# A change to a kernel

A Trainium2 kernel in Tile for eight cores. Each change is traced through the code before it is run; then its result is given, and at the end why.

## The inputs

From the reference program:

~~~python
D_MODEL = 1024
BATCH = 1
SEQ = 128
DEPTH = 1
DEC_BATCH = 1
DEC_SEQ = 512
PAST_LEN = 128
GRID_W = 64
HEAD_DIM = 64
ATTN_DIM = D_MODEL // 2
N_HEADS = ATTN_DIM // HEAD_DIM
N_KV = 2
KV_GROUP = N_HEADS // N_KV
KV_DIM = N_KV * HEAD_DIM
CONV_DIM = D_MODEL - ATTN_DIM
CONV_WIDTH = 3
D_FF = -(-(8 * D_MODEL) // (3 * 256)) * 256
IN_DIM = ATTN_DIM + 2 * KV_DIM + 3 * CONV_DIM
ROT_PAIRS = HEAD_DIM // 4
ROPE_THETA = 10000.0
Q_BLOCK = 128
RMS_EPS = 1e-6
kernel_name = "hymba_diffusion_prefix_step"
_drawn_inputs = setup_float32
def setup_float32(seed: int = 0) -> dict:
    key = jax.random.key(0)
    ks = jax.random.split(key, 20)
    f = jnp.float32
    nrm = lambda k, shape, s: jax.random.normal(k, shape, f) * s
    return {
        "x_prompt": nrm(ks[0], (BATCH, SEQ, D_MODEL), 1.0),
        "x_sample": nrm(ks[1], (DEC_BATCH, DEC_SEQ, D_MODEL), 1.0),
        "c": nrm(ks[2], (DEC_BATCH, D_MODEL), 1.0),
        "cache_k": nrm(ks[3], (DEC_BATCH, DEPTH, PAST_LEN, N_KV, HEAD_DIM), 1.0),
        "cache_v": nrm(ks[4], (DEC_BATCH, DEPTH, PAST_LEN, N_KV, HEAD_DIM), 1.0),
        "c_ctx": nrm(ks[5], (D_MODEL,), 1.0),
        "norm_mix": 1.0 + nrm(ks[6], (DEPTH, D_MODEL), 0.02),
        "norm_ffn": 1.0 + nrm(ks[7], (DEPTH, D_MODEL), 0.02),
        "w_ada": nrm(ks[8], (DEPTH, D_MODEL, 6 * D_MODEL), 0.5 * D_MODEL ** -0.5),
        "b_ada": nrm(ks[9], (DEPTH, 6 * D_MODEL), 0.02),
        "w_in": nrm(ks[10], (DEPTH, D_MODEL, IN_DIM), D_MODEL ** -0.5),
        "q_norm": 1.0 + nrm(ks[11], (DEPTH, HEAD_DIM), 0.02),
        "k_norm": 1.0 + nrm(ks[12], (DEPTH, HEAD_DIM), 0.02),
        "conv_w": nrm(ks[13], (DEPTH, CONV_WIDTH, CONV_DIM), CONV_WIDTH ** -0.5),
        "attn_out_norm": 1.0 + nrm(ks[14], (DEPTH, ATTN_DIM), 0.02),
        "conv_out_norm": 1.0 + nrm(ks[15], (DEPTH, CONV_DIM), 0.02),
        "w_out": nrm(ks[16], (DEPTH, D_MODEL, D_MODEL), D_MODEL ** -0.5),
        "w_gate_up": nrm(ks[17], (DEPTH, D_MODEL, 2 * D_FF), D_MODEL ** -0.5),
        "w_down": nrm(ks[18], (DEPTH, D_FF, D_MODEL), D_FF ** -0.5),
    }
def setup_float32(seed=0):
    import zlib
    import numpy as np
    out = dict(_drawn_inputs(seed))
    spreads = {}
    factors = {'norm_mix': 2.856,
     'norm_ffn': 8.0,
     'q_norm': 8.0,
     'k_norm': 3.159,
     'attn_out_norm': 8.0,
     'conv_out_norm': 8.0}
    for name, (base, spread) in spreads.items():
        noise = np.random.default_rng([zlib.crc32(name.encode()), seed]).standard_normal(out[name].shape)
        drawn = base * np.exp(spread * noise) if base else spread * noise
        out[name] = __import__('jax').numpy.asarray(drawn.astype(out[name].dtype))
    for name, factor in factors.items():
        out[name] = (out[name] * factor).astype(out[name].dtype)
    return out
def setup_inputs():
    return {k: jnp.asarray(v).astype(jnp.bfloat16) for k, v in setup_float32(0).items()}
~~~

## The kernel

This version passes the check below.

~~~python
import numpy as np
import ml_dtypes
import concourse.bass as bass
from concourse import mybir
BF = mybir.dt.bfloat16
F32 = mybir.dt.float32
AF = mybir.ActivationFunctionType
OP = mybir.AluOpType
AX = mybir.AxisListType
EPS = 1e-6
R8 = ("core_a", "core_b", "hbm")
def input_shard_spec():
    return {
        "x_prompt": (None, R8, None),
        "c": (None, R8),
        "c_ctx": (R8,),
        "w_ada": (None, R8, None),
        "w_down": (None, R8, None),
        "conv_w": (None, None, R8),
        "cache_k": (None, None, None, "core_a", None),
        "cache_v": (None, None, None, "core_a", None),
    }
def _rope():
    inv = 1.0 / (10000.0 ** (np.arange(16, dtype=np.float32) / np.float32(16)))
    pos = np.arange(512)
    row = (pos // 64).astype(np.float32)
    col = (pos % 64).astype(np.float32)
    ang = np.stack([row[:, None] * inv, col[:, None] * inv], axis=1).astype(np.float32)
    c, s = np.cos(ang), np.sin(ang)
    C = np.stack([c, c], axis=2).reshape(4, 128, 64).transpose(1, 0, 2)
    S = np.stack([-s, s], axis=2).reshape(4, 128, 64).transpose(1, 0, 2)
    return np.ascontiguousarray(np.stack([C, S], axis=1)).reshape(128, 512).astype(np.float32)
ID, BD, ON, SEL = 0, 128, 256, 384
NCONST = SEL + 64
def _consts():
    t = np.zeros((128, NCONST), np.float32)
    t[:, ID:ID + 128] = np.eye(128)
    t[:64, BD:BD + 64] = 1.0 / 512
    t[64:, BD + 64:BD + 128] = 1.0 / 512
    t[:, ON:ON + 128] = 1.0 / 1024
    for g in range(2):
        for p in range(128):
            t[p, SEL + g * 32 + g * 16 + p % 16] = 1.0
    return t.astype(ml_dtypes.bfloat16)
FT = [(0, 128), (128, 128), (256, 96)]
GRP = [(0, 0, 16), (1, 16, 32), (1, 48, 32)]
def kernel(tc, ins, outs):
    nc = tc.nc
    V, A, P, T, SY = nc.vector, nc.scalar, nc.gpsimd, nc.tensor, nc.sync
    d_const = nc.inline_tensor(_consts(), name="cst")
    d_rope = nc.inline_tensor(_rope(), name="ropet")
    with tc.sbuf_pool(name="sb", bufs=1) as sb, tc.psum_pool(name="ps", bufs=1) as pp:
        def t_(shape, name, dt=BF, tag=None):
            return sb.tile(shape, dt, name=name, tag=tag or name)
        def ps(shape, bank, dt=F32):
            return pp.tile(shape, dt, name=f"ps{bank}", tag=f"b{bank}")
        m1a = t_([128, 8, 32], "m1a", F32)
        m2a = t_([128, 8, 64], "m2a", F32)
        mg = [t_([128, 8, w], f"mg{i}") for i, w in enumerate((32, 48))]
        h2a = [t_([128, 8, 8, w], f"h2a{i}") for i, w in enumerate((32, 48))]
        h2r = [h2a[1][:, :, :, 32:48], h2a[0][:], h2a[1][:, :, :, 0:32]]
        rv = [t_([128, w // 16, 1024], f"rv{i}") for i, (_, _, w) in enumerate(GRP)]
        gall = t_([96, 8, 1024], "gall")
        hX = [t_([128, 8, 4, 80], f"hX{i}") for i in range(2)]
        shared = [m1a, m2a, *hX, *mg, *h2a, *rv, gall]
        with tc.collective(replica_groups=[list(range(8))], shared_outs=[s[:] for s in shared],
                           sems=20) as cc, tc.manual_schedule():
            sems = list(cc.sems)
            def send(dst, src, **kw):
                s = sems.pop(0)
                n = cc.remote_dma_broadcast_einops(dst, src, remote_sem=s, **kw)
                return lambda: cc.wait_inc(s, n, acquire=[dst])
            ct = t_([128, 2], "ct")
            cst = t_([128, NCONST], "cstt")
            vec = t_([56, 128], "vec")
            vec2 = t_([19, 128], "vec2")
            with nc.allow_non_contiguous_dma(reason="tiny column loads"):
                A.dma_start(out=ct[:, 0:1], in_=ins["c_ctx"][:].unsqueeze(1))
                A.dma_start(out=ct[:, 1:2], in_=ins["c"][0, :].unsqueeze(1))
            wa = t_([128, 2048], "wa", tag="sh1")
            xo = t_([80, 1024], "xo")
            SY.dma_start(out=wa[:], in_=ins["w_ada"][0, :, 0:2048])
            A.dma_start(out=cst[:], in_=d_const[:])
            SY.dma_start(out=vec[0:48, :], in_=ins["b_ada"][0].rearrange("(a b) -> a b", b=128))
            SY.dma_start(out=vec[48:56, :], in_=ins["norm_mix"][0].rearrange("(a b) -> a b", b=128))
            A.preload_act_table_set("natural_log_exp_and_others")
            SY.dma_start(out=xo[0:16, :], in_=ins["x_prompt"][0])
            pid = SY.partition_id()
            grp = pid // 4
            for h in range(2):
                SY.dma_start(out=xo[16 + 32 * h:48 + 32 * h, :], in_=ins["x_sample"][0, bass.ds(pid * 32 + 256 * h, 32), :])
            win = ins["w_in"][0].rearrange("(k p) n -> p k n", p=128)
            wqkv = t_([128, 8, 3, 64], "wqkv")
            wkvo = t_([128, 8, 2, 64], "wkvo")
            wc = t_([128, 8, 3, 64], "wc")
            rtab = t_([128, 2, 4, 64], "rtab", F32)
            gk = t_([128, 2, 64], "gk")
            ck = t_([128, 64], "ck")
            vaug = t_([128, 6, 128], "vaug")
            wa2 = t_([128, 4096], "wa2")
            wo = t_([128, 8, 1024], "wo")
            wgu = t_([128, 8, 2, 352], "wgu")
            wg_d = ins["w_gate_up"][0].rearrange("(k p) n -> p k n", p=128)
            wd = t_([128, 3, 1024], "wd")
            kTa = t_([128, 6, 128], "kTa")
            qTa = t_([128, 5, 128], "qTa")
            def loads_0():
                SY.dma_start(out=wqkv[:, :, 0, :], in_=win[:, :, bass.ds(pid * 64, 64)])
                SY.dma_start(out=wqkv[:, :, 1, :], in_=win[:, :, bass.ds(grp * 64 + 512, 64)])
            def loads_0b():
                SY.dma_start(out=wqkv[:, :, 2, :], in_=win[:, :, bass.ds(grp * 64 + 640, 64)])
                for t in range(3):
                    SY.dma_start(out=wc[:, :, t, :], in_=win[:, :, bass.ds(pid * 64 + (768 + 512 * t), 64)])
            def loads_1():
                SY.dma_start(out=rtab[:], in_=d_rope[:].rearrange("a (b c d) -> a b c d", b=2, c=4))
                SY.dma_start(out=gk[:, 0, :], in_=ins["q_norm"][0].partition_broadcast(128))
                SY.dma_start(out=gk[:, 1, :], in_=ins["k_norm"][0].partition_broadcast(128))
                SY.dma_start(out=ck[:], in_=ins["cache_k"][0, 0, :, 0, :])
                for q in range(2):
                    SY.dma_start(out=wkvo[:, :, q, :], in_=win[:, :, bass.ds(grp * -64 + (576 + 128 * q), 64)])
                SY.dma_start(out=vaug[:, 4, 0:64], in_=ins["cache_v"][0, 0, :, 0, :])
                for q in range(2):
                    SY.dma_start(out=wa2[:, q * 2048:2048 + q * 2048], in_=ins["w_ada"][0, :, 2048 + q * 2048:4096 + q * 2048])
                SY.dma_start(out=vec2[0:8, :], in_=ins["norm_ffn"][0].rearrange("(a b) -> a b", b=128))
                SY.dma_start(out=vec2[8:16, 0:64], in_=ins["attn_out_norm"][0].rearrange("(a b) -> a b", b=64))
                SY.dma_start(out=vec2[8:16, 64:128], in_=ins["conv_out_norm"][0].rearrange("(a b) -> a b", b=64))
                SY.dma_start(out=vec2[16:19, 0:64], in_=ins["conv_w"][0])
                SY.dma_start(out=vec2[16:19, 64:128], in_=ins["conv_w"][0])
                SY.dma_start(out=wo[0:64], in_=ins["w_out"][0, 0:512, :].rearrange("(r p) n -> p r n", p=64))
                SY.dma_start(out=wo[64:128], in_=ins["w_out"][0, 512:1024, :].rearrange("(r p) n -> p r n", p=64))
            def loads_2():
                for t in range(2):
                    SY.dma_start(out=wgu[:, :, t, :], in_=wg_d[:, :, bass.ds(pid * 352 + 2816 * t, 352)])
            def loads_3():
                for f, (o, n) in enumerate(FT):
                    SY.dma_start(out=wd[0:n, f, :], in_=ins["w_down"][0, o:o + n, :])
            eps = t_([128, 1], "eps", F32)
            V.memset(eps[:], EPS)
            warm = t_([128, 512], "warm")
            V.memset(warm[:], 0.0)
            V.memset(vaug[:], 1.0)
            V.memset(kTa[64:128], 0.0)
            V.memset(qTa[64:128], 0.0)
            ident = cst[:, ID:ID + 128]
            def keep_warm(n, bank):
                pt = ps([128, 512], bank)
                for _ in range(n):
                    T.matmul(pt[:], warm[:, 0:128], warm[:], start=True, stop=True)
            def rsqrt(out, src, tmp, scale=1.0):
                A.activation(tmp, src, AF.Ln, scale=scale, bias=eps[0:src.shape[0], :])
                A.activation(out, tmp, AF.Exp, scale=-0.5)
            keep_warm(10, 0)
            e1 = t_([128, 2], "e1", F32)
            A.activation(e1[:], ct[:], AF.Exp, scale=-1.0)
            V.tensor_scalar(e1[:], e1[:], 1.0, None, OP.add)
            V.reciprocal(e1[:], e1[:])
            cf = t_([128, 2], "cf", F32)
            V.tensor_tensor(cf[:], e1[:], ct[:], OP.mult)
            cs = t_([128, 2, 2], "cs")
            V.tensor_copy(cs[:, 0, :], cf[:])
            V.tensor_tensor(cs[:, 1, :], cf[:], cs[:, 0, :], OP.subtract)
            vT = t_([128, 56], "vT", F32)
            b8 = t_([128, 48], "b8", F32)
            nm = vT[:, 48:56]
            def ada_bias():
                pvt = ps([128, 56], 7, BF)
                T.transpose(pvt[:], vec[:], cst[0:56, ID:ID + 56])
                V.tensor_copy(vT[:], pvt[:])
                V.tensor_scalar(b8[:], vT[:, 0:48], 0.125, None, OP.mult)
                for o in (8, 32):
                    V.tensor_scalar(b8[:, o:o + 8], b8[:, o:o + 8], 0.125, None, OP.add)
            def ada_send(c0, n, recv, name, w, bank, gate=None):
                pt = ps([128, n, 4], bank)
                for j in range(n):
                    T.matmul(pt[:, j, :], w[:, j * 128:(j + 1) * 128], cs[:].rearrange("p a b -> p (a b)"), start=True, stop=True)
                if c0 == 0:
                    ada_bias()
                part = t_([128, n, 2], name + "p", F32)
                V.tensor_tensor(part[:], pt[:, :, 0:2], b8[:, c0:c0 + n].unsqueeze(2).to_broadcast([128, n, 2]), OP.add)
                V.tensor_tensor(part[:], pt[:, :, 2:4], part[:], OP.add)
                if gate is not None:
                    V.tensor_copy(gate, part[0:1, 0, 0:1])
                return send(recv[:], part[:].rearrange("p a b -> p (a b)"), repeat="R p c -> S p R c")
            def ada_recv(wait, n, recv, name):
                wait()
                m = t_([128, n, 2], name, F32)
                V.tensor_reduce(m[:].rearrange("p a b -> p (a b)"), recv[:].rearrange("p r c -> p c r"), AX.X, OP.add)
                return m
            loads_0()
            w1 = ada_send(0, 16, m1a, "m1", wa, 6, gate=wqkv[0:1, 0, 2, 0:1])
            loads_0b()
            ssx = t_([80, 1], "ssx", F32)
            rx = t_([80, 2], "rx", F32)
            dgf = t_([80, 80], "dgf", F32)
            dg = t_([80, 2, 80], "dg")
            jk = t_([80, 1024], "jk", tag="tcs")
            A.activation(jk[:], xo[:], AF.Square, accum_out=ssx[:])
            rsqrt(rx[:, 0:1], ssx[:], rx[:, 1:2], scale=1.0 / 1024)
            V.tensor_scalar(dgf[:], cst[0:80, ID:ID + 80], rx[:, 0:1], None, OP.mult)
            V.tensor_copy(dg[:, 0, :], dgf[:])
            V.tensor_tensor(dg[:, 1, :], dgf[:], dg[:, 0, :], OP.subtract)
            xtp = [ps([128, 2, 80], (6, 7, 3, 5)[q]) for q in range(4)]
            for k in range(8):
                for t in range(2):
                    T.matmul(xtp[k // 2][:, k % 2, :], xo[:, k * 128:(k + 1) * 128], dg[:, t, :], start=(t == 0), stop=(t == 1))
            xT = t_([128, 8, 80], "xT")
            pt = ps([128, 8, 80], 4, BF)
            for k in range(8):
                T.transpose(pt[:, k, :], xo[:, k * 128:(k + 1) * 128], cst[0:80, ID:ID + 80])
            keep_warm(7, 0)
            m1 = ada_recv(w1, 16, m1a, "m1")
            sh1 = m1[:, 0:8, :]
            a1 = t_([128, 8, 2], "a1", F32)
            V.tensor_tensor(a1[:], m1[:, 8:16, :], nm.unsqueeze(2).to_broadcast([128, 8, 2]), OP.mult)
            hown = t_([128, 8, 80], "hown")
            wx = []
            for q in range(2):
                for b in range(2):
                    for kk in range(2):
                        k = 4 * q + 2 * b + kk
                        src = xtp[2 * q + b][:, kk, :]
                        for c, sl in ((1, slice(16, 80)), (0, slice(0, 16))):
                            if b:
                                A.activation(hown[:, k, sl], src[:, sl], AF.Identity, bias=sh1[:, k, c:c + 1], scale=a1[:, k, c:c + 1])
                            else:
                                V.tensor_scalar(hown[:, k, sl], src[:, sl], a1[:, k, c:c + 1], sh1[:, k, c:c + 1], OP.mult, OP.add)
                wx.append(send(hX[q][:], hown[:, 4 * q:4 * q + 4, :], repeat="R p k t -> S p R k t"))
            V.tensor_copy(rtab[0:1, 0, 0, 0:1], hown[0:1, 7, 0:1])
            loads_1()
            loads_2()
            loads_3()
            V.tensor_copy(xT[:], pt[:])
            hP = t_([128, 8, 128], "hP")
            hS = t_([128, 8, 512], "hS")
            def relayout(k):
                q, kk = k // 4, k % 4
                A.copy(hP[:, k, :].rearrange("p (r u) -> p r u", r=8), hX[q][:, :, kk, 0:16])
                V.tensor_copy(hS[:, k, :].rearrange("p (g r u) -> p r g u", g=2, r=8),
                              hX[q][:, :, kk, 16:80].rearrange("p r (g u) -> p r g u", g=2))
            for q in range(2):
                wx[q]()
                for kk in range(4):
                    relayout(4 * q + kk)
            pP = ps([128, 448], 0)
            pcA = ps([128, 512], 3)
            pU = ps([128, 320], 4)
            gkf = t_([128, 2, 64], "gkf", F32)
            P.tensor_scalar(gkf[:, 0, :], gk[:, 0, :], 0.125, None, OP.mult)
            P.tensor_copy(gkf[:, 1, :], gk[:, 1, :])
            gks = t_([128, 2, 64], "gks", F32)
            def half(ap, h):
                r = ap.rearrange("p t (a h i) -> p t a h i", a=2, h=2)
                return r[:, :, :, h, :]
            for h in range(2):
                P.tensor_copy(half(gks[:], h), half(gkf[:], 1 - h))
            CT = t_([128, 4, 2, 64], "CT", F32)
            ST = t_([128, 4, 2, 64], "ST", F32)
            for t in range(2):
                P.tensor_tensor(CT[:, :, t, :], rtab[:, 0], gkf[:, t, :].unsqueeze(1).to_broadcast([128, 4, 64]), OP.mult)
                P.tensor_tensor(ST[:, :, t, :], rtab[:, 1], gks[:, t, :].unsqueeze(1).to_broadcast([128, 4, 64]), OP.mult)
            pq = pp.tile([128, 4, 256], F32, name="pq", tag="b12")
            catA = [t_([128, 8, w], f"catA{i}") for i, w in enumerate((32, 48))]
            catT = [catA[1][:, :, 32:48], catA[0][:], catA[1][:, :, 0:32]]
            def conv_z(n, gcs, u, name):
                z = t_([128, n + 2], name + "z", F32)
                V.memset(z[64:128, 0:1], 0.0)
                V.memset(z[64:128, n + 1:n + 2], 0.0)
                q = n // 2
                for h in range(2):
                    V.tensor_tensor(z[64:128, 1 + q * h:1 + q * h + q], gcs[64:128, q * h:q * h + q], u[64 * h:64 * h + 64, :], OP.mult)
                y = t_([128, n], name + "y", F32)
                A.activation(y[64:128, :], z[64:128, 1:n + 1], AF.Copy, scale=vT2[64:128, 17:18])
                return z, y
            def conv_y(zy, o, n, gb, dst):
                z, y = zy
                ys = y[64:128, o:o + n]
                V.scalar_tensor_tensor(ys, z[64:128, o:o + n], vT2[64:128, 16:17], ys, OP.mult, OP.add)
                V.scalar_tensor_tensor(ys, z[64:128, o + 2:o + n + 2], vT2[64:128, 18:19], ys, OP.mult, OP.add)
                V.tensor_tensor(dst[64:128], ys.rearrange("p (s u) -> p s u", s=8), gb.rearrange("p (s u) -> p s u", s=8), OP.mult)
            for k in range(8):
                w3 = wqkv[:, k].rearrange("p a b -> p (a b)")
                T.matmul(pP[:, 0:192], hP[:, k, :], w3, start=(k == 0), stop=(k == 7), skip_group_check=True)
                for j in range(4):
                    T.matmul(pq[:, j, 0:192], hS[:, k, j * 128:(j + 1) * 128], w3,
                             start=(k == 0 and j % 2 == 0), stop=(k == 7), skip_group_check=True)
                wgg = wc[:, k, 0:2, :].rearrange("p a b -> p (a b)")
                T.matmul(pcA[:], wgg, hS[:, k, :], start=(k == 0), stop=(k == 7), skip_group_check=True)
                T.matmul(pP[:, 192:320], wgg, hP[:, k, :], start=False, stop=(k == 7), skip_group_check=True)
            vT2 = t_([128, 19], "vT2", F32)
            for k in range(8):
                for h in range(2):
                    T.matmul(pU[64 * h:64 * h + 64, 0:256], wc[:, k, 2, :], hS[:, k, h * 256:(h + 1) * 256],
                             start=(k == 0), stop=(k == 7), skip_group_check=True)
            for k in range(8):
                for h in range(2):
                    T.matmul(pU[64 * h:64 * h + 64, 256:320], wc[:, k, 2, :], hP[:, k, h * 64:(h + 1) * 64],
                             start=False, stop=(k == 7), skip_group_check=True)
            for k in range(8):
                T.matmul(pP[:, 320:448], hP[:, k, :], wkvo[:, k].rearrange("p a b -> p (a b)"),
                         start=False, stop=(k == 7), skip_group_check=True)
            nf = vT2[:, 0:8]
            sqs = t_([128, 4, 2, 64], "sqs", F32)
            ss = t_([128, 2, 4], "ss", F32)
            rr = t_([128, 2, 2, 4], "rr", F32)
            tcs = t_([128, 2, 4, 64], "tcs", F32)
            tss = t_([128, 2, 4, 64], "tss", F32)
            qkr = t_([128, 2, 4, 64], "qkr")
            pqv = pq[:].rearrange("p t (a c) -> p t a c", a=4)
            pkt = ps([64, 6, 128], 6, BF)
            pqt_ = ps([128, 700], 7, BF)
            pqt = pqt_[0:64, 0:640].rearrange("p (a b) -> p a b", a=5)
            pqv2 = pqt_[:, 640:659]
            pdum = ps([128, 512], 5)
            def dummy(n):
                for _ in range(n):
                    T.matmul(pdum[:, 128:512], warm[:, 0:128], warm[:, 0:384], start=True, stop=True)
            dummy(4)
            T.transpose(pkt[:, 4, :], ck[:], ident)
            sqp = t_([128, 3, 64], "sqp", F32)
            ssp = t_([128, 3], "ssp", F32)
            rrp = t_([128, 2, 3], "rrp", F32)
            qkp = t_([128, 2, 64], "qkp")
            kvo = t_([128, 2, 2, 64], "kvo")
            def rope1(a, sl):
                V.tensor_tensor(tcs[:, a, sl], pqv[:, sl, a, :], CT[:, sl, a, :], OP.mult)
                for h in range(2):
                    V.tensor_tensor(half(tss[:, a, sl], h), half(pqv[:, sl, a, :], 1 - h), half(ST[:, sl, a, :], h), OP.mult)
                V.tensor_tensor(tcs[:, a, sl], tcs[:, a, sl], tss[:, a, sl], OP.add)
            def rope2(a, sl):
                n = sl.stop - sl.start
                V.tensor_tensor(qkr[:, a, sl], tcs[:, a, sl], rr[:, 0, a, sl].unsqueeze(2).to_broadcast([128, n, 64]), OP.mult)
            lo, hi = slice(0, 2), slice(2, 4)
            gcs = t_([128, 512], "csg", F32)
            gps = t_([128, 128], "gps", F32)
            A.activation(sqs[:, :, 1, :], pqv[:, :, 1, :], AF.Square)
            V.tensor_tensor(tcs[:, 1], pqv[:, :, 1, :], CT[:, :, 1, :], OP.mult)
            V.tensor_reduce(ss[:, 1, :], sqs[:, :, 1, :], AX.X, OP.add)
            A.activation(sqs[:, :, 0, :], pqv[:, :, 0, :], AF.Square)
            rsqrt(rr[:, 0, 1], ss[:, 1], rr[:, 1, 1], scale=1.0 / 64)
            for h in range(2):
                V.tensor_tensor(half(tss[:, 1], h), half(pqv[:, :, 1, :], 1 - h), half(ST[:, :, 1, :], h), OP.mult)
            V.tensor_tensor(tcs[:, 1], tcs[:, 1], tss[:, 1], OP.add)
            A.copy(gcs[64:128, :], pcA[64:128, :])
            A.copy(vaug[:, 0:4, 0:64], pqv[:, :, 2, :])
            rope2(1, slice(0, 4))
            for j in range(4):
                T.transpose(pkt[:, j, :], qkr[:, 1, j, :], ident)
            V.tensor_reduce(ss[:, 0, :], sqs[:, :, 0, :], AX.X, OP.add)
            rsqrt(rr[:, 0, 0], ss[:, 0], rr[:, 1, 0], scale=1.0 / 64)
            A.copy(kTa[0:64, 0:5, :], pkt[:, 0:5, :])
            for j in range(32):
                T.matmul(pdum[:, j * 4:j * 4 + 4], wa2[:, j * 128:(j + 1) * 128], cs[:].rearrange("p a b -> p (a b)"), start=True, stop=True)
            dummy(3)
            rope1(0, lo)
            rope2(0, lo)
            for j in range(2):
                T.transpose(pqt[:, j, :], qkr[:, 0, j, :], ident)
            A.copy(qTa[0:64, 0:2, :], pqt[:, 0:2, :])
            dummy(2)
            A.activation(sqp[:, 0:2, :].rearrange("p a b -> p (a b)"), pP[:, 0:128], AF.Square)
            rope1(0, hi)
            rope2(0, hi)
            part2 = t_([128, 32, 2], "m2p", F32)
            pd4 = pdum[:, 0:128].rearrange("p (n c) -> p n c", c=4)
            V.tensor_tensor(part2[:], pd4[:, :, 0:2], b8[:, 16:48].unsqueeze(2).to_broadcast([128, 32, 2]), OP.add)
            V.tensor_tensor(part2[:], pd4[:, :, 2:4], part2[:], OP.add)
            w2 = send(m2a[:], part2[:].rearrange("p a b -> p (a b)"), repeat="R p c -> S p R c")
            V.tensor_reduce(ssp[:, 0:2], sqp[:, 0:2], AX.X, OP.add)
            A.copy(gps[64:128, :], pP[64:128, 192:320])
            rsqrt(rrp[:, 0, 0:2], ssp[:, 0:2], rrp[:, 1, 0:2], scale=1.0 / 64)
            sc = ps([128, 4, 128], 5)
            s01 = pp.tile([128, 2, 512], F32, name="s01", tag="b12")
            nmj = t_([128, 2, 4], "nmj", F32)
            nmx = t_([128, 5], "nmx")
            pTj = t_([128, 2, 5, 256], "pTj")
            rec = t_([64, 2, 2, 256], "rec", F32)
            s2 = ps([128, 512], 6)
            s3 = ps([128, 512], 7)
            sj = [s01[:, 0, :], s01[:, 1, :], s2[:], s3[:]]
            def scores(j):
                T.matmul(sj[j], qTa[:, j, :], kTa[:, 0:4, :].rearrange("p a b -> p (a b)"), start=True, stop=True)
            def scores_c(j):
                T.matmul(sc[:, j, :], qTa[:, j, :], kTa[:, 4, :], start=True, stop=True, skip_group_check=True)
            def max_s(j):
                V.tensor_reduce(nmj[:, 0, j:j + 1], sj[j], AX.X, OP.max, negate=True)
            def max_c(h):
                sl = slice(2 * h, 2 * h + 2)
                V.tensor_reduce(nmj[:, 1, sl], sc[:, sl, :], AX.X, OP.max, negate=True)
                V.tensor_tensor(nmx[:, sl], nmj[:, 0, sl], nmj[:, 1, sl], OP.min)
            def pass2(h, s4, sl, between=None):
                q2 = qTa[:, 2 * h:2 * h + 2, :].rearrange("p a b -> p (a b)")
                for b in (2, 0, 1):
                    ii = range(2 * b, min(2 * b + 2, 5))
                    for i in ii:
                        T.matmul(s4[i], kTa[:, i, :], q2, start=(i % 2 == 0), stop=False, skip_group_check=True)
                    for i in ii:
                        for j in range(2):
                            jj = 2 * h + j
                            T.matmul(s4[i][:, j * 128:(j + 1) * 128], nmx[:, jj:jj + 1].to_broadcast([128, 128]), ident,
                                     start=False, stop=True, skip_group_check=True)
                for q, (ap, i0, n) in enumerate(sl):
                    A.activation(pTj[:, h, i0:i0 + n, :], ap, AF.Exp)
                    if q == 0 and between is not None:
                        between(0, st0b[:, 1, :])
            def values_mm(h, po):
                for i in range(5):
                    T.matmul(po, vaug[:, i, :], pTj[:, h, i, :], start=(i == 0), stop=(i == 4), skip_group_check=True)
            def values_ln(h, po):
                A.activation(rec[:, h, 0, :], po[64:128], AF.Ln)
                A.activation(rec[:, h, 1, :], rec[:, h, 0, :], AF.Exp, scale=-1.0)
            def values_mul(h, po):
                V.tensor_tensor(catT[1 + h][0:64], po[0:64].rearrange("p (s u) -> p s u", s=8),
                                rec[:, h, 1, :].rearrange("p (s u) -> p s u", s=8), OP.mult)
            kvs = t_([128, 2, 64], "kvs", F32)
            scores(0)
            scores_c(0)
            scores(1)
            scores_c(1)
            for _ in range(6):
                T.matmul(sc[:, 2:4, :].rearrange("p a b -> p (a b)"), warm[:, 0:128], warm[:, 0:256], start=True, stop=True, skip_group_check=True)
            for j in range(2, 4):
                T.transpose(pqt[:, j, :], qkr[:, 0, j, :], ident)
            for t in (1, 0):
                V.scalar_tensor_tensor(qkp[:, t, :], pP[:, t * 64:t * 64 + 64], rrp[:, 0, t:t + 1], gkf[:, t, :], OP.mult, OP.mult)
            T.transpose(pqv2[:], vec2[:], cst[0:19, ID:ID + 19])
            T.transpose(pkt[:, 5, :], qkp[:, 1, :], ident)
            T.transpose(pqt[:, 4, :], qkp[:, 0, :], ident)
            A.copy(qTa[0:64, 2:5, :], pqt[:, 2:5, :])
            A.copy(vT2[:], pqv2[:])
            A.copy(kTa[0:64, 5, :], pkt[:, 5, :])
            gpb = t_([64, 128], "gpb", F32)
            zc = conv_z(512, gcs, pU[:, 0:256], "cs")
            zp = conv_z(128, gps, pU[:, 256:320], "cp")
            max_s(0)
            max_s(1)
            max_c(0)
            A.copy(vaug[:, 5, 0:64], pP[:, 128:192])
            A.copy(gpb[:], pP[0:64, 192:320])
            A.copy(kvs[:].rearrange("p a b -> p (a b)"), pP[:, 320:448])
            scores(2)
            scores(3)
            pa = ps([128, 4, 128], 0)
            T.matmul(pa[:, 0, :], qTa[:, 4, :], kTa[:, 5, :], start=True, stop=True)
            st0 = pp.tile([128, 2, 512], F32, name="st0", tag="b12")
            st0b = ps([128, 2, 256], 4)
            hv = st0[:].rearrange("p a (b c) -> p (a b) c", b=2)
            pass2(0, [hv[:, i, :] for i in range(4)] + [st0b[:, 0, :]],
                  [(st0b[:, 0, :].unsqueeze(1), 4, 1), (hv[:, 0:2, :], 0, 2), (hv[:, 2:4, :], 2, 2)])
            max_s(2)
            max_s(3)
            scores_c(2)
            scores_c(3)
            max_c(1)
            values_mm(0, st0b[:, 1, :])
            values_ln(0, st0b[:, 1, :])
            V.tensor_reduce(nmx[:, 4:5], pa[:, 0, :], AX.X, OP.max, negate=True)
            st1 = [ps([128, 2, 256], b) for b in (6, 7, 5)]
            pass2(1, [st1[i // 2][:, i % 2, :] for i in range(5)],
                  [(st1[2][:, 0:1, :], 4, 1), (st1[0][:], 0, 2), (st1[1][:], 2, 2)])
            conv_y(zc, 0, 256, pcA[0:64, 0:256], catT[1])
            values_mul(0, st0b[:, 1, :])
            wmg = [None] * 2
            wmg[0] = send(mg[0][:], catA[0][:], rearrange="R p S c -> S p R c")
            w2()
            conv_y(zp, 0, 128, gpb[:], catT[0])
            m2t = t_([128, 32, 2], "m2", F32)
            m2 = m2t
            a2 = t_([128, 8, 2], "a2", F32)
            g2b = t_([128, 8, 2], "g2b")
            G2 = t_([128, 2, 1024], "G2", F32)
            xmb = t_([128, 8, 80], "xmb")
            dtile = {}
            SUBS = (((1, 0, 32),), ((2, 0, 32), (0, 32, 16)))
            def dense(d, out):
                w = (32, 48)[d]
                m = mg[d]
                subs = [(slice(a, a + n), GRP[i][0], slice(GRP[i][1], GRP[i][1] + n), n) for i, a, n in SUBS[d]]
                pd2 = [t[:, 0:5 * w].rearrange("p (n t) -> p n t", n=5) for t in dtile[d]]
                msq = t_([128, 8, w], f"msq{d}")
                A.activation(msq[:], m[:], AF.Square)
                mgg = t_([128, 8, w], f"mgg{d}")
                V.tensor_tensor(mgg[:], m[:], vT2[:, 8:16].unsqueeze(2).to_broadcast([128, 8, w]), OP.mult)
                for r in range(8):
                    T.matmul(pd2[0][:, 4, :], cst[:, BD:BD + 128], msq[:, r, :], start=(r == 0), stop=(r == 7), skip_group_check=True)
                rr = t_([128, 4, w], f"rrd{d}", F32)
                yield
                rsqrt(rr[:, 0, :], pd2[0][:, 4, :], rr[:, 1, :])
                mgs = t_([128, 8, w], f"mgs{d}")
                yield
                V.tensor_tensor(mgs[:], mgg[:], rr[:, 0, :].unsqueeze(1).to_broadcast([128, 8, w]), OP.mult)
                yield
                xm = xma[d]
                xsq = t_([128, 8, w], f"xsq{d}")
                xa = t_([128, 8, w], f"xa{d}", F32)
                for nn in range(8):
                    for r in range(8):
                        T.matmul(pd2[nn // 4][:, nn % 4, :], wo[:, r, nn * 128:(nn + 1) * 128], mgs[:, r, :], start=(r == 0), stop=(r == 7), skip_group_check=True)
                yield
                H = (slice(0, 4), slice(4, 8))
                for n2, sl in enumerate(H):
                    for ts, c, xs, n in subs:
                        V.tensor_tensor(xm[:, sl, ts], pd2[n2][:, 0:4, ts], m2[:, sl, c:c + 1].to_broadcast([128, 4, n]), OP.mult)
                for ts, c, xs, n in subs:
                    for sl in (H if d == 0 else (slice(0, 8),)):
                        V.tensor_tensor(xm[:, sl, ts], xm[:, sl, ts], xT[:, sl, xs], OP.add)
                        A.activation(xsq[:, sl, ts], xm[:, sl, ts], AF.Square)
                for ts, c, xs, n in subs:
                    V.tensor_tensor(xa[:, :, ts], xm[:, :, ts], a2[:, :, c:c + 1].to_broadcast([128, 8, n]), OP.mult)
                yield
                for nn in range(8):
                    T.matmul(pd2[1][:, 4, :], cst[:, ON:ON + 128], xsq[:, nn, :], start=(nn == 0), stop=(nn == 7), skip_group_check=True)
                yield
                rsqrt(rr[:, 2, :], pd2[1][:, 4, :], rr[:, 3, :])
                yield
                V.tensor_tensor(xa[:], xa[:], rr[:, 2, :].unsqueeze(1).to_broadcast([128, 8, w]), OP.mult)
                h2 = t_([128, 8, w], f"h2{d}")
                for ts, c, xs, n in subs:
                    V.tensor_tensor(h2[:, :, ts], xa[:, :, ts], m2[:, 8:16, c:c + 1].to_broadcast([128, 8, n]), OP.add)
                out.append(send(h2a[d][:], h2[:], repeat="R p k t -> S p R k t"))
                yield
            xma = [t_([128, 8, w], f"xma{d}", F32) for d, w in enumerate((32, 48))]
            xms = [xma[1][:, :, 32:48], xma[0][:], xma[1][:, :, 0:32]]
            def keep_xm(i):
                _, o, w = GRP[i]
                A.copy(xmb[:, :, o:o + w], xms[i])
            act = [t_([128, 3, w // 16, 8, 16], f"act{i}") for i, (_, _, w) in enumerate(GRP)]
            gu = {}
            def gate_up(i, f, pg, pu, ts=(0, 1)):
                _, _, w = GRP[i]
                fo, fm = FT[f]
                for t in ts:
                    pt = (pg, pu)[t]
                    for k in range(8):
                        T.matmul(pt[0:fm, :], wgu[:, k, t, fo:fo + fm], h2r[i][:, :, k, :], start=(k == 0), stop=(k == 7), skip_group_check=True)
            def glu(i, f, pg, pu):
                _, _, w = GRP[i]
                ng = w // 16
                fo, fm = FT[f]
                sg = sb.tile([128, 8 * w], F32, name="sg", tag=f"sg{i}", bufs=2)
                A.activation(sg[0:fm, :], pg[0:fm, :], AF.Silu)
                V.tensor_tensor(act[i][0:fm, f].rearrange("p g r u -> p r g u"),
                                pu[0:fm, :].rearrange("p (r g u) -> p r g u", r=8, g=ng),
                                sg[0:fm, :].rearrange("p (r g u) -> p r g u", r=8, g=ng), OP.mult)
            pdn = [t_([128, w // 16, 1024], f"pd{i}", tag=("pd0", "sh1", "pd2")[i]) for i, (_, _, w) in enumerate(GRP)]
            def down(i, banks):
                c, _, w = GRP[i]
                q = 0
                for g in range(w // 16):
                    for n in range(2):
                        pt = ps([128, 512], banks[q % len(banks)])
                        q += 1
                        for f, (fo, fm) in enumerate(FT):
                            T.matmul(pt[:], act[i][0:fm, f, g].rearrange("p r u -> p (r u)"), wd[0:fm, f, n * 512:(n + 1) * 512], start=(f == 0), stop=(f == 2))
                        V.tensor_tensor(pdn[i][:, g, n * 512:(n + 1) * 512], pt[:], G2[:, c, n * 512:(n + 1) * 512], OP.mult)
                    yield
                wrs[i] = send(rv[i][:], pdn[i][:], rearrange="R (S u) g n -> S (R u) g n")
                yield
            wrs = {}
            gbase = [0, 32, 64]
            def final(i, b1, b2, out, pieces=(slice(0, 1024),)):
                c, o, w = GRP[i]
                pt = ps([128, 8, w], b1)
                for n in range(8):
                    for g in range(w // 16):
                        T.matmul(pt[:, n, :], rv[i][:, g, n * 128:(n + 1) * 128], cst[:, SEL + g * 32:SEL + g * 32 + w],
                                 start=(g == 0), stop=(g == w // 16 - 1), skip_group_check=True)
                fT = t_([128, 8, w], f"fT{i}")
                V.tensor_tensor(fT[:], pt[:], xms[i], OP.add)
                yield
                po = ps([w, 1024], b2, BF)
                for n in range(8):
                    T.transpose(po[:, n * 128:(n + 1) * 128], fT[:, n, :], ident)
                fo_t = t_([w, 1024], f"fo{i}")
                V.tensor_copy(fo_t[:, 0:512], po[:, 0:512])
                A.copy(fo_t[:, 512:1024], po[:, 512:1024])
                b = gbase[i]
                out.extend(send(gall[b:b + w, :, sl], fo_t[:, sl], repeat="R p n -> S p R n") for sl in pieces)
                yield
            def store(i, wait, sl=slice(0, 1024)):
                wait()
                if i == 0:
                    SY.dma_start(out=outs[0][0].rearrange("(r u) n -> u r n", u=16), in_=gall[0:16])
                else:
                    SY.dma_start(out=outs[1][0].rearrange("(h r v) n -> h v r n", h=2, r=8)[i - 1][:, :, sl], in_=gall[32 * i:32 * i + 32, :, sl])
            def g2rows(ci, pts):
                for n in range(2):
                    for j in range(4):
                        T.matmul(pts[n][:, j * 128:(j + 1) * 128], g2b[:, n * 4 + j, ci:ci + 1].to_broadcast([128, 128]), ident, start=True, stop=True, skip_group_check=True)
                return [lambda n=n: A.copy(G2[:, ci, n * 512:(n + 1) * 512], pts[n]) for n in range(2)]
            wh = []
            d0, d1 = dense(0, wh), dense(1, wh)
            def step(d, n=1):
                for _ in range(n):
                    next(d)
            wmg[0]()
            pb12 = pp.tile([128, 2, 512], F32, name="pb12", tag="b12")
            dtile[0] = [ps([128, 512], 4)[:], pb12[:, 0, :]]
            for _ in range(3):
                T.matmul(dtile[0][1], warm[:, 0:128], warm[:], start=True, stop=True, skip_group_check=True)
            step(d0)
            V.tensor_reduce(m2t[:].rearrange("p a b -> p (a b)"), m2a[:].rearrange("p r c -> p c r"), AX.X, OP.add)
            V.tensor_copy(g2b[:], m2[:, 24:32, :])
            T.matmul(pa[:, 1, :], kTa[:, 5, :], qTa[:, 4, :], start=True, stop=False, skip_group_check=True)
            T.matmul(pa[:, 1, :], nmx[:, 4:5].to_broadcast([128, 128]), ident, start=False, stop=True, skip_group_check=True)
            pTp = t_([128, 128], "pTp")
            step(d0)
            A.activation(pTp[:], pa[:, 1, :], AF.Exp)
            values_mm(1, st1[2][:, 1, :])
            step(d0)
            V.tensor_tensor(a2[:], m2[:, 16:24, :], nf.unsqueeze(2).to_broadcast([128, 8, 2]), OP.mult)
            values_ln(1, st1[2][:, 1, :])
            T.matmul(pa[:, 2, :], vaug[:, 5, :], pTp[:], start=True, stop=True, skip_group_check=True)
            recp = t_([64, 2, 128], "recp", F32)
            A.activation(recp[:, 0, :], pa[64:128, 2, :], AF.Ln)
            A.activation(recp[:, 1, :], recp[:, 0, :], AF.Exp, scale=-1.0)
            step(d0)
            conv_y(zc, 256, 256, pcA[0:64, 256:512], catT[2])
            values_mul(1, st1[2][:, 1, :])
            V.tensor_tensor(catT[0][0:64], pa[0:64, 2, :].rearrange("p (s u) -> p s u", s=8),
                            recp[:, 1, :].rearrange("p (s u) -> p s u", s=8), OP.mult)
            wmg[1] = send(mg[1][:], catA[1][:], rearrange="R p S c -> S p R c")
            step(d0)
            cG1 = g2rows(1, [ps([128, 512], b)[:] for b in (0, 5)])
            for _ in range(2):
                T.matmul(dtile[0][1][:, 256:512], warm[:, 0:128], warm[:, 0:256], start=True, stop=True, skip_group_check=True)
            step(d0)
            wmg[1]()
            dtile[1] = [ps([128, 512], 6)[:], ps([128, 512], 7)[:]]
            step(d1)
            step(d0)
            step(d0)
            pg2 = pp.tile([128, 2, 512], F32, name="pg2", tag="b12")
            cG0 = g2rows(0, [pg2[:, 0, :], pg2[:, 1, :]])
            pdm = ps([128, 512], 4)
            for _ in range(3):
                T.matmul(pdm[:, 0:256], warm[:, 0:128], warm[:, 0:256], start=True, stop=True)
            step(d1, 2)
            cG1[1]()
            cG1[0]()
            cG0[0]()
            step(d1)
            step(d1)
            gb = [ps([128, 2, 256], b) for b in (4, 0)]
            wh[0]()
            gate_up(1, 0, gb[0][:, 0, :], gb[0][:, 1, :], (0,))
            step(d1)
            gate_up(1, 0, gb[0][:, 0, :], gb[0][:, 1, :], (1,))
            step(d1, 2)
            cG0[1]()
            A.activation(sqp[:, 2, :], kvs[:, 0, :], AF.Square)
            V.tensor_reduce(ssp[:, 2:3], sqp[:, 2, :], AX.X, OP.add)
            rsqrt(rrp[:, 0, 2:3], ssp[:, 2:3], rrp[:, 1, 2:3], scale=1.0 / 64)
            gate_up(1, 1, gb[1][:, 0, :], gb[1][:, 1, :])
            gb.append(ps([128, 2, 256], 3))
            glu(1, 0, gb[0][:, 0, :], gb[0][:, 1, :])
            gate_up(1, 2, gb[2][:, 0, :], gb[2][:, 1, :])
            glu(1, 1, gb[1][:, 0, :], gb[1][:, 1, :])
            glu(1, 2, gb[2][:, 0, :], gb[2][:, 1, :])
            keep_xm(0)
            V.scalar_tensor_tensor(kvo[:, 0, 1, :], kvs[:, 0, :], rrp[:, 0, 2:3], gkf[:, 1, :], OP.mult, OP.mult)
            V.tensor_copy(kvo[:, 1, 1, :], kvs[:, 1, :])
            V.tensor_copy(kvo[:, 0, 0, :], qkp[:, 1, :])
            V.tensor_copy(kvo[:, 1, 0, :], vaug[:, 5, 0:64])
            wh[1]()
            for t in range(2):
                SY.dma_start(out=outs[2 + t][0, 0], in_=kvo[:, t])
            g2 = [ps([128, 2, 256], (6, 7, 5)[f]) for f in range(3)]
            wg1, wg2 = [], []
            f1 = final(1, 3, 4, wg1)
            HN = (slice(0, 512), slice(512, 1024))
            f2 = final(2, 3, 6, wg2, HN)
            for f in range(3):
                gate_up(2, f, g2[f][:, 0, :], g2[f][:, 1, :])
                glu(2, f, g2[f][:, 0, :], g2[f][:, 1, :])
                if f == 0:
                    step(down(1, (4, 0, 3, 6)), 3)
            wrs[1]()
            step(f1)
            dn2 = down(2, (0, 6, 7, 5))
            step(dn2)
            step(f1)
            step(dn2, 2)
            store(1, wg1[0])
            gp = [ps([128, 256], (7, 0, 4)[f])[:] for f in range(3)]
            for f in range(3):
                gate_up(0, f, gp[f][:, 0:128], gp[f][:, 128:256])
                glu(0, f, gp[f][:, 0:128], gp[f][:, 128:256])
            wrs[2]()
            step(f2, 2)
            c, o, w = GRP[0]
            fo_t = t_([w, 1024], "fo0")
            wr = []
            for n in range(2):
                pt = ps([128, 512], (7, 5)[n])
                for f, (fo, fm) in enumerate(FT):
                    T.matmul(pt[:], act[0][0:fm, f, 0].rearrange("p r u -> p (r u)"), wd[0:fm, f, n * 512:(n + 1) * 512], start=(f == 0), stop=(f == 2))
                V.tensor_tensor(pdn[0][:, 0, n * 512:(n + 1) * 512], pt[:], G2[:, c, n * 512:(n + 1) * 512], OP.mult)
                wr.append(send(rv[0][:, :, n * 512:(n + 1) * 512], pdn[0][:, :, n * 512:(n + 1) * 512], rearrange="R (S u) g n -> S (R u) g n"))
            pf = [ps([w, 512], b) for b in (0, 4)]
            for n in range(2):
                for j in range(4):
                    T.matmul(pf[n][:, j * 128:(j + 1) * 128], xmb[:, n * 4 + j, o:o + w], ident, start=(j == 0), stop=False, skip_group_check=True)
            for sl, wt in zip(HN, wg2):
                store(2, wt, sl)
            wg = []
            for n in range(2):
                sl = slice(n * 512, (n + 1) * 512)
                wr[n]()
                T.matmul(pf[n][:], cst[:, SEL:SEL + w], rv[0][:, 0, sl], start=False, stop=True, skip_group_check=True)
                (V.tensor_copy if n else A.copy)(fo_t[:, sl], pf[n][:])
                wg.append(send(gall[0:w, :, sl], fo_t[:, sl], repeat="R p n -> S p R n"))
            for n in range(2):
                sl = slice(n * 512, (n + 1) * 512)
                wg[n]()
                SY.dma_start(out=outs[0][0].rearrange("(r u) n -> u r n", u=16)[:, :, sl], in_=gall[0:16, :, sl])
~~~

## The check

Each version is built for the chip and then run in the instruction-level simulator with its race detector on. The run must end, and the outputs must be finite and agree with the reference within bounds. A version can fail by a data race, a semaphore race, a deadlock, NaN or inf, wrong values, a read of memory that it has not written, or a refusal by the build. The simulator fills memory that was never written with NaN and refuses most reads of bytes that still belong to an earlier tile. Tile gives a tile its slot at its first write; tiles of one tag take their slots in the order in which the code first writes them, while other ready work may be reordered; a deadlock over slots is found when the kernel is built. The race detector takes semaphore waits and drains, with what follows from them, as order. Queue order serves between TensorE's matmuls and transposes, except in the row-tile case below; on another engine it does not order a compute instruction's write after an earlier compute instruction's read, whatever the distance. It also counts as data races, when nothing orders them, two engines on one PSUM bank and 32-partition quadrant, reads included; two matmuls from different row tiles of one tiling mode into one bank and quadrant; and two Pool instructions in which different Q7 cores both read or both write the same 16 partitions, the cores being counted from each operand's start partition. A wait on an engine's compute instruction covers its earlier compute instructions. Most reads of SBUF or PSUM bytes last written under another tensor's name are refused, padding included.

## Change 1, to the kernel above

~~~diff
--- before.py
+++ after.py
@@ -81,14 +81,14 @@
             xo = t_([80, 1024], "xo")
             SY.dma_start(out=wa[:], in_=ins["w_ada"][0, :, 0:2048])
             A.dma_start(out=cst[:], in_=d_const[:])
-            SY.dma_start(out=vec[0:48, :], in_=ins["b_ada"][0].rearrange("(a b) -> a b", b=128))
-            SY.dma_start(out=vec[48:56, :], in_=ins["norm_mix"][0].rearrange("(a b) -> a b", b=128))
             A.preload_act_table_set("natural_log_exp_and_others")
-            SY.dma_start(out=xo[0:16, :], in_=ins["x_prompt"][0])
             pid = SY.partition_id()
             grp = pid // 4
             for h in range(2):
                 SY.dma_start(out=xo[16 + 32 * h:48 + 32 * h, :], in_=ins["x_sample"][0, bass.ds(pid * 32 + 256 * h, 32), :])
+            SY.dma_start(out=xo[0:16, :], in_=ins["x_prompt"][0])
+            SY.dma_start(out=vec[0:48, :], in_=ins["b_ada"][0].rearrange("(a b) -> a b", b=128))
+            SY.dma_start(out=vec[48:56, :], in_=ins["norm_mix"][0].rearrange("(a b) -> a b", b=128))
             win = ins["w_in"][0].rearrange("(k p) n -> p k n", p=128)
             wqkv = t_([128, 8, 3, 64], "wqkv")
             wkvo = t_([128, 8, 2, 64], "wkvo")
@@ -163,21 +163,19 @@
             b8 = t_([128, 48], "b8", F32)
             nm = vT[:, 48:56]
             def ada_bias():
-                pvt = ps([128, 56], 7, BF)
+                pvt = pp.tile([128, 56], BF, name="pvt", tag="b12")
                 T.transpose(pvt[:], vec[:], cst[0:56, ID:ID + 56])
                 V.tensor_copy(vT[:], pvt[:])
                 V.tensor_scalar(b8[:], vT[:, 0:48], 0.125, None, OP.mult)
-                for o in (8, 32):
-                    V.tensor_scalar(b8[:, o:o + 8], b8[:, o:o + 8], 0.125, None, OP.add)
+                V.tensor_scalar(b8[:, 32:40], b8[:, 32:40], 0.125, None, OP.add)
             def ada_send(c0, n, recv, name, w, bank, gate=None):
                 pt = ps([128, n, 4], bank)
                 for j in range(n):
                     T.matmul(pt[:, j, :], w[:, j * 128:(j + 1) * 128], cs[:].rearrange("p a b -> p (a b)"), start=True, stop=True)
-                if c0 == 0:
-                    ada_bias()
                 part = t_([128, n, 2], name + "p", F32)
-                V.tensor_tensor(part[:], pt[:, :, 0:2], b8[:, c0:c0 + n].unsqueeze(2).to_broadcast([128, n, 2]), OP.add)
-                V.tensor_tensor(part[:], pt[:, :, 2:4], part[:], OP.add)
+                pc = t_([128, n, 2], name + "q", F32)
+                V.tensor_copy(pc[:], pt[:, :, 0:2])
+                V.tensor_tensor(part[:], pt[:, :, 2:4], pc[:], OP.add)
                 if gate is not None:
                     V.tensor_copy(gate, part[0:1, 0, 0:1])
                 return send(recv[:], part[:].rearrange("p a b -> p (a b)"), repeat="R p c -> S p R c")
@@ -207,11 +205,13 @@
             pt = ps([128, 8, 80], 4, BF)
             for k in range(8):
                 T.transpose(pt[:, k, :], xo[:, k * 128:(k + 1) * 128], cst[0:80, ID:ID + 80])
+            ada_bias()
             keep_warm(7, 0)
             m1 = ada_recv(w1, 16, m1a, "m1")
+            V.tensor_tensor(m1[:], m1[:], vT[:, 0:16].unsqueeze(2).to_broadcast([128, 16, 2]), OP.add)
             sh1 = m1[:, 0:8, :]
             a1 = t_([128, 8, 2], "a1", F32)
-            V.tensor_tensor(a1[:], m1[:, 8:16, :], nm.unsqueeze(2).to_broadcast([128, 8, 2]), OP.mult)
+            V.scalar_tensor_tensor(a1[:], m1[:, 8:16, :], 1.0, nm.unsqueeze(2).to_broadcast([128, 8, 2]), OP.add, OP.mult)
             hown = t_([128, 8, 80], "hown")
             wx = []
             for q in range(2):
@@ -269,8 +269,9 @@
                 for h in range(2):
                     V.tensor_tensor(z[64:128, 1 + q * h:1 + q * h + q], gcs[64:128, q * h:q * h + q], u[64 * h:64 * h + 64, :], OP.mult)
                 y = t_([128, n], name + "y", F32)
-                A.activation(y[64:128, :], z[64:128, 1:n + 1], AF.Copy, scale=vT2[64:128, 17:18])
                 return z, y
+            def conv_a(zy, n):
+                A.activation(zy[1][64:128, :], zy[0][64:128, 1:n + 1], AF.Copy, scale=vT2[64:128, 17:18])
             def conv_y(zy, o, n, gb, dst):
                 z, y = zy
                 ys = y[64:128, o:o + n]
@@ -429,11 +430,11 @@
             A.copy(vT2[:], pqv2[:])
             A.copy(kTa[0:64, 5, :], pkt[:, 5, :])
             gpb = t_([64, 128], "gpb", F32)
-            zc = conv_z(512, gcs, pU[:, 0:256], "cs")
-            zp = conv_z(128, gps, pU[:, 256:320], "cp")
             max_s(0)
             max_s(1)
             max_c(0)
+            zc = conv_z(512, gcs, pU[:, 0:256], "cs")
+            zp = conv_z(128, gps, pU[:, 256:320], "cp")
             A.copy(vaug[:, 5, 0:64], pP[:, 128:192])
             A.copy(gpb[:], pP[0:64, 192:320])
             A.copy(kvs[:].rearrange("p a b -> p (a b)"), pP[:, 320:448])
@@ -445,7 +446,8 @@
             st0b = ps([128, 2, 256], 4)
             hv = st0[:].rearrange("p a (b c) -> p (a b) c", b=2)
             pass2(0, [hv[:, i, :] for i in range(4)] + [st0b[:, 0, :]],
-                  [(st0b[:, 0, :].unsqueeze(1), 4, 1), (hv[:, 0:2, :], 0, 2), (hv[:, 2:4, :], 2, 2)])
+                  [(st0b[:, 0, :].unsqueeze(1), 4, 1), (hv[:, 0:2, :], 0, 2), (hv[:, 2:4, :], 2, 2)], lambda *a: conv_a(zc, 512))
+            conv_a(zp, 128)
             max_s(2)
             max_s(3)
             scores_c(2)
@@ -557,7 +559,7 @@
                 yield
             wrs = {}
             gbase = [0, 32, 64]
-            def final(i, b1, b2, out, pieces=(slice(0, 1024),)):
+            def final(i, b1, b2, out):
                 c, o, w = GRP[i]
                 pt = ps([128, 8, w], b1)
                 for n in range(8):
@@ -571,11 +573,18 @@
                 for n in range(8):
                     T.transpose(po[:, n * 128:(n + 1) * 128], fT[:, n, :], ident)
                 fo_t = t_([w, 1024], f"fo{i}")
-                V.tensor_copy(fo_t[:, 0:512], po[:, 0:512])
-                A.copy(fo_t[:, 512:1024], po[:, 512:1024])
                 b = gbase[i]
-                out.extend(send(gall[b:b + w, :, sl], fo_t[:, sl], repeat="R p n -> S p R n") for sl in pieces)
-                yield
+                if i == 1:
+                    V.tensor_copy(fo_t[:, 0:512], po[:, 0:512])
+                    A.copy(fo_t[:, 512:1024], po[:, 512:1024])
+                    out.append(send(gall[b:b + w], fo_t[:], repeat="R p n -> S p R n"))
+                    yield
+                for sl in HN:
+                    A.copy(fo_t[:, sl], po[:, sl])
+                    yield
+                    out.append(send(gall[b:b + w, :, sl], fo_t[:, sl], repeat="R p n -> S p R n"))
+                yield
+            HN = (slice(0, 512), slice(512, 1024))
             def store(i, wait, sl=slice(0, 1024)):
                 wait()
                 if i == 0:
@@ -667,8 +676,7 @@
             g2 = [ps([128, 2, 256], (6, 7, 5)[f]) for f in range(3)]
             wg1, wg2 = [], []
             f1 = final(1, 3, 4, wg1)
-            HN = (slice(0, 512), slice(512, 1024))
-            f2 = final(2, 3, 6, wg2, HN)
+            f2 = final(2, 3, 6, wg2)
             for f in range(3):
                 gate_up(2, f, g2[f][:, 0, :], g2[f][:, 1, :])
                 glu(2, f, g2[f][:, 0, :], g2[f][:, 1, :])
@@ -686,7 +694,7 @@
                 gate_up(0, f, gp[f][:, 0:128], gp[f][:, 128:256])
                 glu(0, f, gp[f][:, 0:128], gp[f][:, 128:256])
             wrs[2]()
-            step(f2, 2)
+            step(f2)
             c, o, w = GRP[0]
             fo_t = t_([w, 1024], "fo0")
             wr = []
@@ -695,7 +703,11 @@
                 for f, (fo, fm) in enumerate(FT):
                     T.matmul(pt[:], act[0][0:fm, f, 0].rearrange("p r u -> p (r u)"), wd[0:fm, f, n * 512:(n + 1) * 512], start=(f == 0), stop=(f == 2))
                 V.tensor_tensor(pdn[0][:, 0, n * 512:(n + 1) * 512], pt[:], G2[:, c, n * 512:(n + 1) * 512], OP.mult)
+                if n == 1:
+                    step(f2, 2)
                 wr.append(send(rv[0][:, :, n * 512:(n + 1) * 512], pdn[0][:, :, n * 512:(n + 1) * 512], rearrange="R (S u) g n -> S (R u) g n"))
+                if n == 0:
+                    step(f2)
             pf = [ps([w, 512], b) for b in (0, 4)]
             for n in range(2):
                 for j in range(4):
~~~

### Trace

1. The diff in order:
 - The loads of `vec` and of `xo[0:16]` move after the `x_sample` loads on the SP queue.
 - `ada_bias` puts `pvt` under tag `b12` (was bank 7) and adds 0.125 to `b8[:, 32:40]` only.
 - `ada_send` drops the bias and adds the SBUF tile `m1q` (`pc`). `ada_bias()` runs after the `xo` transposes.
 - `m1` gets `vT[:, 0:16]` after the reduction; `a1` becomes a `scalar_tensor_tensor`.
 - `conv_z` loses its activation, which moves to `conv_a`. The `conv_z` calls move after `max_c(0)`, and `conv_a(zc)` is passed to `pass2` as `between`.
 - `final` loses `pieces`, has a branch for i == 1, and yields more often. `HN` moves up, and the `f2` steps are spread over the last down loop.

2. Loads. Do `xo` or `vec` lose a writer? `xo` rows 16:48, 48:80 and 0:16 are still written, as are `vec` rows 0:48 and 48:56. `pid` is set before its use in `bass.ds(pid * 32 + 256 * h, 32)`. The first reader of `xo` is the Square into `jk`, and the first of `vec` is the transpose in `ada_bias`; both come later in the code, so Tile records the dependency. This closes.

3. `pvt` in `b12`. Is anything alive there? The other `b12` tiles are `pq`, `s01`, `st0`, `pb12` and `pg2`, each 4096 bytes per partition. `pvt` is first written during `ada_bias`, before the first `pq` matmul, so the order of first writes is pvt, pq, s01, and so on. The only reader of `pvt` is `V.tensor_copy(vT[:], pvt[:])`, and nothing that this copy needs comes after `pq`, so the release makes no cycle.

4. Is the slot too small, since the first tile needs one bank? A tag's slot is sized to the largest of its tiles. The tags b0, b3 to b7 take six banks and `b12` two, which gives eight. A stale column in `pq` is excluded: only columns 0:192 of each j are read, and matmuls write those. j = 0 and j = 2 carry `start`, each clearing its own bank, so j = 1 and j = 3 overwrite on k = 0. The Trainium skill's PSUM page states that clearing covers the whole 2 KiB bank for the quadrants written. The transpose left in `pvt` has no effect.

5. `ada_send`. `pt` is [128,16,4] in bank 6. `pc` copies columns 0:2 and `part` adds columns 2:4, so only one PSUM input enters each VectorE instruction. `part` is whole before `gate` reads it and before the send. `m1q` is 16*2*4 = 128 bytes per partition; it is a new name with its own tag, and the growth is small. `xtp[0]` in bank 6 waits for those two V reads.

6. Is the bias arithmetic equal? Before, each of eight cores added b/8, and 1/8 for chunks 8:16, so the sum held b and 1. Now the sum holds neither. `m1` gains `vT[:, 0:16]`, the undivided b, and `a1` = (m1[8:16] + 1.0) * nm. `sh1` is a view of `m1` taken after the in-place add. `vT` is written by `ada_bias` before this V instruction, and both columns c get the same bias, as before. For the second part, `b8[:, 16:48]` is still b/8, with chunks 32:40, the `m2[:, 16:24]` used in `a2`, still raised by 1/8. All are equal, up to rounding in float32.

7. Operands of the new instructions: `m1`, `vT` and `nm` are float32 in SBUF, start at partition 0 and broadcast over the last dimension with shapes [128,16,2] and [128,8,2]. They are legal and start in one quadrant.

8. `conv_z` later. Is `pU` (bank 4) still held when it is read? The next bank 4 tile is `st0b`, first written in `pass2(0)`, after both `conv_z` calls in the code, so it waits for those V reads. V now runs `max_s(0)`, `max_s(1)`, `max_c(0)` first. These need `scores(0)`, `scores(1)` and `sc[:, 0:2]`, all issued earlier on TensorE and dependent on no output of `conv_z`. No cycle appears.

9. `conv_a`. Who writes `y` before `conv_y`? `pass2` calls `between(0, st0b[:, 1, :])` once, at q = 0 of h = 0; the lambda takes any arguments and `st0b` is already bound. It writes y[64:128, 0:512] from z[64:128, 1:513]. z columns 0 and 513 are memset and 1:513 come from the two halves of 256. `conv_a(zp, 128)` follows `pass2(0)`. The first `conv_y(zc, 0, 256, ...)` is after `pass2(1)`, `conv_y(zp...)` after that, and `conv_y(zc, 256, 256...)` later still. `vT2[:, 17:18]` was copied by ScalarE earlier. `AF.Copy` there takes the same scale as before. No stale read is left.

10. `f1`. Does the missing else run the HN loop for i = 1? The first `step(f1)` stops after the fT add; the second enters `if i == 1`, copies, sends and yields. Nothing steps `f1` again, so `wg1` has one entry, the one `store(1, wg1[0])` uses, and no second send occurs.

11. `f2`, counted: step 1 ends after fT. At n = 0, step 2 transposes into `po` (bank 6, 32 partitions, 2048 bytes) and copies columns 0:512. At n = 1, step 3 sends half 0 and copies 512:1024; step 4 sends half 1 and reaches the last yield. `wg2` holds two waits, matching `zip(HN, wg2)`. `StopIteration` is not reached.

12. Do the banks meet? The loop uses 7 and 5, `po` uses 6, final's `pt` uses 3, and `pf` uses 0 and 4 afterwards. Bank 6 was last used by `dn2`, whose V reads precede. The second half's `A.copy` into `fo2` is disjoint from the bytes that the first send reads.

13. Semaphores: sends number 1 + 2 + 1 + 2 + 2 + 2 + 1 + 2 + 2 + 2 = 17 of 20. `sems.pop(0)` runs in the same order on all cores, each wait closes over its own semaphore, and each destination half in `gall[64:96]` is distinct. The `rv[0]` halves are sent after their own `pdn[0]` write and are waited for later. `HN` is bound before any `final` body runs.

14. The riskiest new access is `pvt` opening tag `b12` with a smaller tile than those that follow. It closes by the max-size rule and by its single V reader preceding `pq`. The other candidate, `y` unwritten before `conv_y`, closes by `conv_a` inside and after `pass2(0)`. No failing step was found, so a pass is forecast.

Verdict before the run: it passes the check (chance of passing: 88 in 100).

### Result

The version passed the check.

## Why change 1 passed

A near version deadlocked:

~~~text
concourse.bass_interp.DeadlockException: Deadlock detected!
Tile ps7_247 (needed by I-248, InstMatmult from kernel.py::167) is waiting for a slot of tag 'b7' of pool 'ps' (bufs=1); all of that tag's slots are held by ps7_218.
If the tiles on a line above must be live at the same time, raise bufs= for their tag or give some of them another tag.
Core 0, ins I-249, InstTensorCopy from kernel.py::168 deadlocked waiting for instruction I-248, InstMatmult from kernel.py::167 to complete in instruction I-249
Core 0, ins I-250, InstTensorScalarPtr from kernel.py::169 deadlocked waiting for instruction I-249, InstTensorCopy from kernel.py::168 to complete in instruction I-250
[cut]
~~~

From that version to this one:

~~~diff
--- before.py
+++ after.py
@@ -164,5 +164,5 @@
             nm = vT[:, 48:56]
             def ada_bias():
-                pvt = ps([128, 56], 7, BF)
+                pvt = pp.tile([128, 56], BF, name="pvt", tag="b12")
                 T.transpose(pvt[:], vec[:], cst[0:56, ID:ID + 56])
                 V.tensor_copy(vT[:], pvt[:])
~~~

The change moves `ada_bias()` from inside `ada_send`, ahead of the `xtp` tiles, to after the `xo` transposes, where the `xtp` tiles are already written. `xtp` fills banks 6, 7, 3 and 5, so tag `b7` (bufs=1) then holds `xtp[1]`. That tile is released only after the `hown` instructions read it. They need `sh1` and `a1`, which now need `m1` plus `vT[:, 0:16]`, and `vT` is copied from `pvt`.

With `pvt = ps([128, 56], 7, BF)`, as in the near version, `pvt` waits for the slot that `xtp[1]` holds while `xtp[1]` waits on `pvt`. The message gives the first half: `ps7_247`, needed by the transpose at line 167, waits for a slot of `b7`, all held by `ps7_218`, which is `xtp[1]`, the only `b7` tile written before `pvt` there; and `I-249`, the InstTensorCopy at line 168 that fills `vT`, waits for `I-248`. That the readers of `xtp[1]` wait for `vT` is read from the code, not from the printed lines.

`pvt = pp.tile([128, 56], BF, name="pvt", tag="b12")` breaks the cycle. No `b12` tile is written before it, and `pq`, the next, waits for its slot only until the copy to `vT` has read `pvt`. The deciding rule, that a tile takes its slot at first write and a tag with bufs=1 has one, comes from the check's text and the message. In the kernel before the change bank 7 was safe, because `pvt` was written and read before `xtp[1]`.

On a chip. No chip run of this version is shown, and a pass in the simulator leaves that open.

The trace in hindsight. The forecast was right. Step 3 decided it: `pvt` is the first tile of `b12`, and its single reader needs nothing after `pq`. Step 14 names the same access as the riskiest. The trace did not say that the old bank 7 would now deadlock against `xtp[1]`, which is why the tag had to change; the near version's run shows it. The recount agrees: 17 sends of 20 semaphores, four advances of `f2` against four yields, two entries in `wg2`, and `z` columns 0 and 513 for n = 512. The result settles the doubts over `conv_a`, `f2` and `b12`, for the simulator.

To carry over. When a PSUM tile's first write is moved later in a schedule with one slot per tag, list which tile holds that tag there and whether that tile's readers depend, through any chain, on the moved tile.
